# A change to a kernel

A Trainium2 kernel in Tile. Each change is traced through the code before it is run; then its result is given, and at the end why.

## The inputs

From the reference program:

~~~python
D_MODEL = 1024
BATCH = 1
SEQ = 512
DEPTH = 2
N_A_LAYERS = DEPTH // 2
N_B_LAYERS = DEPTH - N_A_LAYERS
Q_BLOCK = 128
NEG_INF = -1e30
NORM_EPS = 1e-6
NSA_HEADS = 16
NSA_GROUPS = 4
NSA_HPG = NSA_HEADS // NSA_GROUPS
NSA_DH = 64
CMP_BLOCK = 32
CMP_STRIDE = 16
CMP_HIDDEN = 256
SLC_BLOCK = 64
SLC_TOP = 16
WINDOW = 512
FORCE_SCORE = 1e4
NSA_IN_WIDTH = NSA_HEADS * NSA_DH + 6 * NSA_GROUPS * NSA_DH + 3 * NSA_HEADS
MLA_HEADS = 8
QK_NOPE = 128
QK_ROPE = 64
MLA_V = 128
Q_LORA = 384
KV_LORA = 256
ROPE_THETA = 10000.0
FFN_HIDDEN = -(-8 * D_MODEL // (3 * 256)) * 256
kernel_name = 'yoco_nsa_mla_hybrid'
_gather_bg = jax.vmap(jax.vmap(lambda src, idx: src[idx]))
~~~

The reference program's inputs, by name, type and shape:

~~~text
x: float32 [1, 512, 1024]
a_attn_norm: float32 [1, 1024]
a_w_in: float32 [1, 1024, 2608]
a_q_norm: float32 [1, 64]
a_kcmp_norm: float32 [1, 64]
a_kslc_norm: float32 [1, 64]
a_kwin_norm: float32 [1, 64]
a_cmp_pos_k: float32 [1, 32, 64]
a_cmp_pos_v: float32 [1, 32, 64]
a_cmp_k_w1: float32 [1, 2048, 256]
a_cmp_k_b1: float32 [1, 256]
a_cmp_k_w2: float32 [1, 256, 64]
a_cmp_v_w1: float32 [1, 2048, 256]
a_cmp_v_b1: float32 [1, 256]
a_cmp_v_w2: float32 [1, 256, 64]
a_w_out: float32 [1, 1024, 1024]
kv_norm: float32 [1024]
kv_w_a: float32 [1024, 320]
kv_c_norm: float32 [256]
kv_w_b: float32 [256, 2048]
kv_k_norm: float32 [192]
b_attn_norm: float32 [1, 1024]
b_w_q_a: float32 [1, 1024, 384]
b_q_a_norm: float32 [1, 384]
b_w_q_b: float32 [1, 384, 1536]
b_q_norm: float32 [1, 192]
b_w_out: float32 [1, 1024, 1024]
ffn_norm: float32 [2, 1024]
ffn_w_gate_up: float32 [2, 1024, 5632]
ffn_w_down: float32 [2, 2816, 1024]
~~~

## The kernel

This version passes the check below. Parts that the changes do not touch are left out, as marked.

~~~python
from contextlib import ExitStack
import numpy as np
import concourse.bass as bass
import concourse.tile as tile
from concourse import mybir
F32 = mybir.dt.float32
F32R = mybir.dt.float32r
AF = mybir.ActivationFunctionType
ALU = mybir.AluOpType
PSUM = bass.MemoryType.PSUM
P = 128
T = 512
NT = T // P
D = 1024
NC = D // P
EPS = 1e-6
HEADS = 16
GROUPS = 4
DH = 64
MH = 8
NOPE = 128
ROPE = 64
# ... lines 23 to 26 left out
BIG = 1e33
VECS = [("at", 8), ("f0", 8), ("f1", 8), ("kv", 8), ("ba", 8), ("kvc", 2), ("qa", 3), ("kn", 1), ("qn", 1),
        ("q", 1), ("ks", 1), ("kw", 1), ("kc", 1), ("rowok", 1), ("pos_k", 16), ("pos_v", 16)]
# ... lines 30 to 36 stand in the diff
        self.pool = pool
        self.raws = []
        self.pieces = []
        self.n_dma = self.n_high = self.n_low = self.n_take = 0
# ... lines 41 to 47 stand in the diff
        return len(self.raws) - 1
    def piece(self, key, r, k0, nk, c0, n):
        self.pieces.append((key, r, k0, nk, c0, n))
    def _dma(self):
        ap, nk, n, gain, eng = self.raws[self.n_dma]
        t = self.pool.tile([P, WRAW], F32, tag="wraw", name="wraw", bufs=3)
# ... lines 54 to 57 left out
    def _high(self):
        nc = self.nc
        key, r, k0, nk, c0, n = self.pieces[self.n_high]
        gain = self.raws[r][3]
# ... lines 62 to 68 stand in the diff
        else:
            for k in range(nk):
                nc.scalar.activation(hv[:, k], src[:, k], AF.Copy, scale=gain[:, k0 + k:k0 + k + 1])
        self.high[self.n_high] = (src, hv)
        self.n_high += 1
    def _low(self):
        nc = self.nc
# ... lines 76 to 82 stand in the diff
            e.tensor_tensor(lv, src, hv.bitcast(F32), op=ALU.subtract)
        else:
            for k in range(nk):
                nc.vector.scalar_tensor_tensor(lv[:, k], src[:, k], gain[:, k0 + k:k0 + k + 1], hv[:, k].bitcast(F32),
                                               op0=ALU.mult, op1=ALU.subtract)
# ... lines 88 to 96 left out
    def look(self, high, low):
        last = len(self.pieces)
        while self.n_high < min(self.n_take + high, last):
# ... lines 100 to 106 stand in the diff
        self.look(1 + high, 1 + low)
        r = self.pieces[i][1]
        while self.n_dma <= min(r + self.dma_ahead, len(self.raws) - 1):
            self._dma()
        self.n_take += 1
        return self.conv.pop(i)
# ... lines 113 to 121 left out
def in_order(entries):
    out, pos = [], 0
    for lag, f in entries:
        out.append((pos + lag, f))
        if lag == 0:
            pos += 1
    return [f for _, f in sorted(out, key=lambda e: e[0])]
def merge(a, b):
# ... lines 130 to 142 stand in the diff
        self.W = Weights(tc, self.wp)
    def run(self):
        self.consts()
        self.plan()
        self.nsa()
# ... lines 148 to 156 stand in the diff
    def xT(self, d):
        return self.xTs[d // 4][:, d % 4]
    def new_xhl(self):
        self.xH = self.main.tile([P, NC, T], F32R, tag="xh", name="xH")
        self.xL = self.main.tile([P, NC, T], F32R, tag="xl", name="xL")
    def mm(self, out, lhsT, rhs, start, stop):
        self.nc.tensor.matmul(out, lhsT, rhs, start=start, stop=stop)
    def mm3(self, out, lh, ll, rh, rl, start, stop):
        self.mm(out, lh, rh, start, False)
        self.mm(out, lh, rl, False, False)
        self.mm(out, ll, rh, False, stop)
    def split(self, hi, lo, src, scale=None):
# ... lines 169 to 180 left out
    def consts(self):
        nc, a = self.nc, self.a
        tmp = self.main.tile([P, T], F32, tag="ssq", name="idtmp")[:, :P]
        nc.gpsimd.memset(tmp, 0.0)
        nc.gpsimd.affine_select(out=tmp, in_=tmp, compare_op=ALU.not_equal, fill=1.0,
                                base=0, pattern=[[-1, P]], channel_multiplier=1)
# ... lines 187 to 193 stand in the diff
        nc.vector.memset(self.ones, 1.0)
        warm = self.cst.tile([P, 1], F32, name="warm")
        nc.scalar.activation(warm, self.ones[:, :1], AF.Exp)
        nv = sum(n for _, n in VECS)
        self.vec = self.cst.tile([P, nv], F32, name="vec")
# ... lines 199 to 202 left out
            self.v[name] = self.vec[:, o:o + n]
            o += n
    def more_consts(self):
# ... lines 206 to 212 stand in the diff
        self.gk = []
        for nm in ("ks", "kw", "kc"):
            g = self.cst.tile([P, 1], F32, name="gq" + nm)
            nc.vector.tensor_scalar(g, v[nm], v["q"], -(DH ** -0.5), op0=ALU.mult, op1=ALU.mult)
            self.gk.append(g)
        self.g_qn = self.cst.tile([P, 1], F32, name="g_qn")
# ... lines 219 to 227 stand in the diff
        def kcols(key, w_, K, c0, n, eng="dve", ks=2, gain=None, step=4):
            for k0 in range(0, K, step):
                nk = min(step, K - k0)
                r = W.raw(w_, k0, nk, c0, n, gain, eng)
                for k in range(0, nk, ks):
                    W.piece(key, r, k, min(ks, nk - k), 0, n)
        for u in self.LEAD + sum(self.FILL1, ()):
            if u in self.UNITS:
                c0, n, eng = self.UNITS[u]
# ... lines 237 to 246 stand in the diff
                for up in range(2):
                    kcols(f"gu{layer}", wg, NC, FF * up + 256 * jp, 256)
            for dp in range(D // 256):
                kcols(f"dn{layer}", wd, NFC, 256 * dp, 256)
        ffn(0)
        wka, wqa = a["kv_w_a"], a["b_w_q_a"][0]
        for k0, nk in ((0, 3), (3, 3), (6, 2)):
# ... lines 254 to 256 left out
        for k0, nk in ((0, 3), (3, 3), (6, 2)):
# ... lines 258 to 260 left out
        wkb, wqb, wbo = a["kv_w_b"], a["b_w_q_b"][0], a["b_w_out"][0]
        def up(key, w_, nk, n, p, eng):
            r = W.raw(w_, 0, nk, n * p, n, None, eng)
            for k in range(nk):
                W.piece(f"{key}{p}", r, k, 1, 0, n)
        def out(q, d0, d1, eng):
            for dd in range(d0, d1):
                kcols(f"bo{q}", wbo[512 * q:512 * q + 512], 4, 256 * dd, 256, eng)
        for key, p in (("kb", 0), ("qb", 0), ("kb", 1), ("qb", 1), ("qb", 2), ("kb", 2), ("qb", 3)):
# ... lines 270 to 276 stand in the diff
        self.ssq = self.main.tile([P, T], F32, name="ssq", tag="ssq")
    def finish_chunk(self, d, tmp, gain=None, tag=("qu", 2)):
        nc = self.nc
        x = self.xT(d)
        self.split(self.xH[:, d], self.xL[:, d], x, None if gain is None else gain[:, d:d + 1])
        if d == 0:
            nc.scalar.activation(self.ssq, x, AF.Square)
        else:
            sq = tmp.tile([P, T], F32, tag=tag[0], name="sq", bufs=tag[1])
            nc.scalar.activation(sq, x, AF.Square)
            nc.gpsimd.tensor_tensor(self.ssq, self.ssq, sq, op=ALU.add)
# ... lines 288 to 294 stand in the diff
        ms = tmp.tile([P, NT], F32, tag="ms", name="ms")
        self.mm(ps, self.ones, self.ssq, True, True)
        self.diagonals(ms, ps, [slice(t * P, (t + 1) * P) for t in range(NT)])
        nc.vector.tensor_scalar(ms, ms, 1.0 / D, EPS, op0=ALU.mult, op1=ALU.add)
# ... lines 299 to 301 left out
    def nsa(self):
        with ExitStack() as ctx:
            kp = self.pool(ctx, "nsa_keep")
            self.kn = [kp.tile([P, NT, 256], F32, name=f"kn{br}") for br in range(2)]
            self.V = kp.tile([P, 2, NT, GROUPS, P], F32R, name="V")
            self.sg = kp.tile([P, NT, 48], F32, name="sg")
# ... lines 308 to 324 stand in the diff
        ss = tmp.tile([P, 8], F32, tag="hss", name="hss", bufs=4)
        def squares():
            nc.scalar.activation(dst, v, AF.Square)
        def factors():
            nc.vector.tensor_reduce(ss, dst, axis=mybir.AxisListType.X, op=ALU.add)
# ... lines 330 to 335 left out
        def scaled():
            nc.vector.tensor_tensor(dst, v, ss.unsqueeze(2).to_broadcast([P, 8, DH]), op=ALU.mult)
        return squares, factors, scaled
    def keys_feat(self, ps, br, g, nb):
        nc = self.nc
        c = 32 * br
# ... lines 342 to 349 stand in the diff
        nc.vector.scalar_tensor_tensor(kl[:, c:], tr[:DH], gk, kh[:DH, c:].bitcast(F32),
                                       op0=ALU.mult, op1=ALU.subtract)
        if br:
# ... lines 353 to 359 stand in the diff
        tok = slice(i * P, (i + 1) * P)
        st = {"tiles": []}
        def head(h):
            if h == 0:
                st["sums"] = sb.tile([P, 4], F32, tag="sums", name="sums", bufs=4)
                st["mins"] = sb.tile([P, 8], F32, tag="mins", name="mins", bufs=4)
                if br:
                    st["c"] = sb.tile([P, 4, 32], F32, tag="sc", name="sc", bufs=2)
                    st["cm"] = sb.tile([P, 4], F32, tag="cm", name="cm", bufs=2)
                    st["cc"] = sb.tile([P, 4], F32, tag="cc", name="cc", bufs=2)
            kh, kl = self.kts[br, g]
            slope = 2.0 ** (-8.0 * (4 * g + h + 1) / HEADS)
            q = self.qs[:, 4 * g + h, tok]
# ... lines 373 to 379 stand in the diff
            m = 3e38
            parts = [(S[0][:, c0:c0 + w], 0, w)] if len(S) == 1 else [(S[0][:, c0:c0 + 256], 0, 256),
                                                                    (S[1][:, :w - 256], 256, w)]
            for j, (src, lo, hi) in enumerate(parts):
# ... lines 384 to 391 left out
            nc.scalar.activation(sp[:, :w], sp[:, :w], AF.Exp, bias=m, scale=-1.0,
                                 accum_out=st["sums"][:, h:h + 1])
            st["tiles"].append(sp)
            if h > 1:
                normed(h - 2)
# ... lines 397 to 409 stand in the diff
            nc.vector.tensor_reduce(cc, c, axis=mybir.AxisListType.X, op=ALU.add)
            nc.vector.reciprocal(cc, cc)
# ... lines 412 to 419 stand in the diff
        nc = self.nc
# ... lines 421 to 483 stand in the diff
        for n in range(len(steps) + 1):
            a = score(*steps[n]) if n < len(steps) else []
            body, end = value(*prev) if prev else ([], [])
            weave(merge(a, tail + body), fills[n])
            tail = end
            prev = steps[n] if n < len(steps) else None
        for f in tail + fills[len(steps) + 1]:
            f()
    def nsa_sel(self, ctx):
        nc, a, W = self.nc, self.a, self.W
# ... lines 494 to 501 stand in the diff
        for c in range(NC):
            xc.append(self.new_sp())
            nc.sync.dma_start(xc[c], x[:, c])
            if c % 2 == 0:
                W.prefetch(c // 2 + 1, min(c // 2 + 1, 2))
# ... lines 507 to 513 stand in the diff
        blk = cbuf[:, :1024].rearrange("p (s m g j) -> p s m g j", s=2, m=4, g=GROUPS)
        kc2 = cbuf[:, 1024:].rearrange("p (g f r d) -> p g f r d", f=2, g=GROUPS, r=2)
        kcT = cbuf[:, 1024:].rearrange("p (g j) -> p g j", g=GROUPS)
        nc.gpsimd.memset(cbuf[:, :1024].rearrange("p (m j) -> p m j", j=32)[:, :, 31:32], 0.0)
        rs = {}
        cur = {}
# ... lines 520 to 526 left out
            st = ps.tile([P, T], F32, tag="pt", name="rowst", bufs=2)
# ... lines 528 to 546 left out
        def banks(u, b):
            if u == "q0":
                return [ps.tile([P, T], F32, tag="S", name="acc", bufs=2) for _ in range(2)]
            if u == "vwg" and b == 0:
                return [ps.tile([P, T], F32, tag="acc", name="acc", bufs=3),
                        ps.tile([P, T], F32, tag="pv", name="acc", bufs=1)]
            return [ps.tile([P, T], F32, tag="acc", name="acc", bufs=3) for _ in range(2)]
        def projection(u):
            st = {}
            def product(k, b, t):
                if k == 0 and b == 0 and t == 0:
                    st["banks"] = banks(u, b)
                if b == 0 and t == 0:
                    st["w"] = W.take(u)
                wh, wl = st["w"]
                o = st["banks"][b][:, t * 256:t * 256 + 256]
                if u in ("kc", "vc"):
                    tok = slice(256 * b + t, 256 * b + t + 255, 2)
                else:
                    tok = slice((2 * b + t) * P, (2 * b + t + 1) * P)
                for kk in range(2):
                    c = 2 * k + kk
                    self.mm3(o, self.xH[:, c, tok], self.xL[:, c, tok], wh[:, kk], wl[:, kk],
                             c == 0 and t == 0, c == NC - 1 and t == 1)
# ... lines 571 to 592 left out
                st["w2"] = w = sb.tile([P, 2, 4, 2, DH], F32R, tag="qhl", name="qhl", bufs=1)
                self.split(w[:, :, :, 0], w[:, :, :, 1], st["u"][b].rearrange("p (t h) d -> p t h d", t=2))
            def q_feat(b, hp):
                tr = ps.tile([P, 2, 2, P], F32R, tag="pt", name="trq", bufs=2)
                for h in range(2):
                    for t in range(2):
                        nc.tensor.transpose(tr[:, h, t], st["w2"][:, t, 2 * hp + h].rearrange("p r d -> p (r d)"),
                                            self.identr)
# ... lines 601 to 634 left out
        def compression(kv):
# ... lines 636 to 640 left out
                tr = ps.tile([P, 2, 256], F32, tag="pt", name="trc", bufs=2)
# ... lines 642 to 652 left out
            def halves(k):
                self.split(blkHL[:, k % 2, 0], blkHL[:, k % 2, 1], blk[:, k % 2].rearrange("p m g j -> p m (g j)"))
            def product(k, j):
                if k == 0 and j == 0:
                    st["acc"] = ps.tile([P, T], F32, tag="acc", name="accm", bufs=3)
                wh, wl = W.take("w1" + kv)
                for kk in range(2):
                    m = 4 * k + 2 * j + kk
                    self.mm3(st["acc"][:, :256], blkHL[:, k % 2, 0, m % 4], blkHL[:, k % 2, 1, m % 4],
                             wh[:, kk], wl[:, kk], m == 0, m == 15)
# ... lines 663 to 665 left out
                nc.vector.tensor_tensor(z, st["acc"][:, :256], st["b1"], op=ALU.add)
# ... lines 667 to 678 left out
                tr = ps.tile([P, T], F32, tag="acc", name="trh", bufs=3)
# ... lines 680 to 696 left out
            def k_feat():
                tr = ps.tile([P, T], F32, tag="acc", name="trkc", bufs=3)
                nc.tensor.transpose(tr[:, :P], st["kn"].rearrange("p r d -> p (r d)"), self.ident)
                nc.scalar.activation(self.KcH, tr[:, :P], AF.Copy, scale=self.gk[2])
                nc.vector.scalar_tensor_tensor(self.KcL, tr[:DH, :P], self.gk[2][:DH],
                                               self.KcH[:DH].bitcast(F32), op0=ALU.mult, op1=ALU.subtract)
            def v_out():
                o = ps.tile([P, T], F32, tag="acc", name="cmpo", bufs=3)
                for g in range(GROUPS):
# ... lines 706 to 712 stand in the diff
                out += [(0, lambda k=k, j=j: product(k, j)) for j in range(2)]
                if k < 2:
                    out += [(-0.95, lambda k=k: prepare(k + 2)), (1, lambda k=k: halves(k + 2))]
            out += [(-0.9, gelu_a), (0.1, gelu_b), (1.1, gelu_c), (2.1, hidden)]
            if kv == "k":
                return out + [(4.1, k_out), (5.1, k_factor), (6.1, k_scaled), (7.1, k_feat)]
            return out + [(4.1, v_out)]
        def work(units, extra=()):
            out = sum([compression(u[2:]) if u in ("w1k", "w1v") else projection(u) for u in units], [])
            return in_order(out + list(extra))
# ... lines 723 to 789 stand in the diff
        with ExitStack() as ctx:
            sb = self.pool(ctx, f"ffn{layer}_sb")
            ps = self.pool(ctx, f"ffn{layer}_ps", PSUM)
# ... lines 793 to 795 left out
            key = f"gu{layer}"
            acc = None
# ... lines 798 to 804 left out
            for jp in range(NFC // 2):
                acc = [[ps.tile([P, T], F32, tag="acc", name="acc", bufs=6) for _ in range(2)] for _ in range(2)]
                for up in range(2):
                    for pc in range(4):
                        wh, wl = W.take(key)
                        for j in range(2):
                            cs = slice(j * P, (j + 1) * P)
# ... lines 812 to 826 left out
            key = f"dn{layer}"
            if not last:
                self.begin_stage()
                for dp in range(NC // 2):
                    acc = [ps.tile([P, T], F32, tag="acc", name="dacc", bufs=6) for _ in range(2)]
                    for pc in range(NFC // 2):
                        wh, wl = W.take(key)
                        for j in range(2):
                            cs = slice(j * P, (j + 1) * P)
# ... lines 836 to 843 left out
            else:
                for dp in range(NC // 2):
                    acc = [ps.tile([P, T], F32, tag="acc", name="dacc", bufs=6) for _ in range(2)]
# ... lines 847 to 867 left out
        self.M0 = self.main.tile([P, T], F32, tag="dist", name="M0")
# ... lines 869 to 893 left out
    def mla_attn(self, sb, ps):
        nc, W = self.nc, self.W
        BANKS = {"S": 2, "pt": 2, "pv": 1, "acc": 3}
# ... lines 897 to 903 left out
        low = {}
# ... lines 905 to 909 left out
            def product(c, t):
                if c == 0:
                    st[t] = bank(tags[t], "acc")
                if t == 0:
                    st["w"] = W.take(key)
                wh, wl = st["w"]
                self.mm3(st[t][:, :width], self.xH[:, c, tok(t)], self.xL[:, c, tok(t)], wh[:, 0], wl[:, 0],
                         c == 0, c == NC - 1)
# ... lines 918 to 923 left out
                junk = sb.tile([P, T], F32R, tag="ph", name="lsq", bufs=2)
# ... lines 925 to 972 left out
        pc = {}
        def tokens(part):
            if "tok" not in low:
                low["tok"] = self.main.tile([P, NC * T], F32, tag="xl", name="tok_buf")
# ... lines 977 to 986 left out
            def product(t, k):
                if t == 0:
                    st["w"].append(W.take(f"kb{p}"))
                    if k == 0:
                        V[p] = [sb.tile([P, 2, NT, P], F32R, tag="V" + x, name="V" + x, bufs=2) for x in "HL"]
                if k == 0:
                    st[t] = bank("acc", "kacc")
                wh, wl = st["w"][k]
                self.mm3(st[t], ckH[:, k, tok(t)], ckL[:, k, tok(t)], wh[:, 0], wl[:, 0], k == 0, k == 1)
# ... lines 996 to 1012 left out
                    nc.gpsimd.tensor_scalar(tokens("kp")[:, t, h], kpe[:, t].unsqueeze(1).to_broadcast([P, 2, ROPE]),
                                            ss[:, h:h + 1], 1.0, op0=ALU.mult, op1=ALU.mult)
# ... lines 1015 to 1022 left out
            def product(t, k):
                if t == 0:
                    st["w"].append(W.take(f"qb{p}", *((1, 0) if k == 2 else ())))
                if k == 0:
                    st[t] = bank("acc", "qacc")
                wh, wl = st["w"][k]
                self.mm3(st[t][:, :384], qaH[:, k, tok(t)], qaL[:, k, tok(t)], wh[:, 0], wl[:, 0], k == 0, k == 2)
                if t == NT - 1:
                    W.look(min(k, 1), 1 if k else 0)
# ... lines 1032 to 1062 left out
                    nc.tensor.transpose(tr[:, tok(t)], src.rearrange("p r d -> p (r d)") if part == "kp" else src, self.ident)
# ... lines 1064 to 1090 left out
        def keys_feat(h):
            return feature_major("kn", h) + feature_major("kp", h)
        def queries_feat(p):
            return feature_major("qn", 2 * p) + feature_major("qn", 2 * p + 1) + feature_major("qp", 2 * p)
        sps = {}
        def score_pieces(h):
            st = {}
            def block(n):
                d, i = hd[h], QORDER[n]
                w = P * (i + 1)
                nk = max(256, w)
                hf = slice(64 * (h % 2), 64 * (h % 2) + 64)
                S = bank("S", "S")
                So = S[:, :nk]
                self.mm(So, d["qnH"][:, tok(i)], d["knH"][:, :nk], True, False)
                self.mm(So, d["qnH"][:, tok(i)], d["knL"][:, :nk], False, False)
                self.mm(So, d["qnL"][:, tok(i)], d["knH"][:, :nk], False, False)
                self.mm(So, d["qp"][:, tok(i)], d["kpH"][:, :nk], False, False)
                self.mm(So, d["qp"][hf, tok(i)], d["kpL"][hf, :nk], False, True)
                big = i >= 2
                sp = sb.tile([P, T if big else 256], F32, tag="spA" if big else "spB", name="sp", bufs=4)
                m = sb.tile([P, 2], F32, tag="st", name="st", bufs=6)
                nc.vector.tensor_tensor_reduce(out=sp[:, :w], in0=S[:, :w], in1=self.M0[:, T - w:], op0=ALU.add,
                                               op1=ALU.min, scale=1.0, scalar=3e38, accum_out=m[:, 0:1])
                nc.scalar.activation(sp[:, :w], sp[:, :w], AF.Exp, bias=m[:, 0:1], scale=-1.0, accum_out=m[:, 1:2])
                sps[h, i] = sp
                st[n] = m
                if n:
                    normed(n - 1)
            def normed(n):
                i = QORDER[n]
                sp, r = sps[h, i][:, :P * (i + 1)], st[n][:, 1:2]
                nc.vector.reciprocal(r, r)
                nc.gpsimd.tensor_scalar(sp, sp, r, 1.0, op0=ALU.mult, op1=ALU.mult)
            return [lambda n=n: block(n) for n in range(NT)] + [lambda: normed(NT - 1)]
# ... lines 1126 to 1128 left out
        def value_pieces(h):
            st = {}
            def transposed(b):
                pt = bank("pt", "pt")
# ... lines 1133 to 1137 left out
                else:
                    ph, pl = [sb.tile([P, T], F32R, tag="p" + x, name="p" + x, bufs=2) for x in "hl"]
                    st[b] = pt[:, c:], ph[:, c:], pl[:, c:], (ph[:, c:], pl[:, c:])
                nc.scalar.copy(st[b][1], st[b][0])
            def low_part(b):
                src, ph, pl, _ = st[b]
                nc.vector.tensor_tensor(pl, src, ph.bitcast(F32), op=ALU.subtract)
            def product(b):
                if b == 0:
                    st["pv"] = bank("pv", "pv")
                ph, pl = st[b][3]
                VH, VL = [v[:, h % 2, b] for v in V[h // 2]]
                o = st["pv"][:, min(b * P, T - 256):]
                self.mm(o, VH, ph, b == 0, False)
                self.mm(o, VL, ph, False, False)
                self.mm(o, VH, pl, False, b == NT - 1)
# ... lines 1154 to 1157 left out
            def low_out():
                oh, ol = oT[h // 2]
                nc.vector.tensor_tensor(ol[:, h % 2], st["pv"], oh[:, h % 2].bitcast(F32), op=ALU.subtract)
            body = [lambda: transposed(0)]
            for b in range(NT):
                if b + 1 < NT:
                    body.append(lambda b=b: (low_part(b), transposed(b + 1)))
                else:
                    body.append(lambda b=b: low_part(b))
                body.append(lambda b=b: product(b))
# ... lines 1168 to 1174 stand in the diff
        lead += down("qa", QL, QL, ("S", "S", "acc", "acc"), q_parts, self.v["qa"], 4)
        for f in in_order(lead + keys(0)[:0]):
            f()
        for f in in_order(keys(0) + queries(0) + keys_feat(0) + keys_feat(1) + keys(1) + queries_feat(0)):
            f()
        fills = [[] for _ in range(MH + 2)]
        fills[0] = in_order(queries(1) + keys_feat(2))
        both = in_order(keys_feat(3) + queries_feat(1) + queries(2))
        fills[1], fills[2] = both[:len(both) // 2 + 4], both[len(both) // 2 + 4:]
        fills[3] = in_order(keys(2) + queries_feat(2) + keys_feat(4) + keys_feat(5))
        fills[4] = in_order(queries(3))
        fills[5] = in_order(keys(3) + queries_feat(3) + keys_feat(6) + keys_feat(7) + o_pieces(0, 8))
        fills[6] = in_order(o_pieces(8, 20))
# ... lines 1188 to 1200 stand in the diff
    u = np.arange(T)[None, :] - (T - P)
    dist = np.where(u <= p, (p - u).astype(f), f(BIG)).astype(f)
    mask = np.where(u <= p, f(0), f(BIG)).astype(f)
# ... lines 1204 to 1209 left out
    def rows(v):
# ... lines 1211 to 1215 left out
def layouts(a):
# ... lines 1217 to 1220 left out
    src = {
# ... lines 1222 to 1228 left out
    rows = {"b1k": a["a_cmp_k_b1"][0], "b1v": a["a_cmp_v_b1"][0],
# ... lines 1230 to 1253 left out
~~~

## The check

Each version is built for the chip and then run in the instruction-level simulator with its race detector on. The run must end, and the outputs must be finite and agree with the reference within bounds. A version can fail by a data race, a semaphore race, a deadlock, NaN or inf, wrong values, a read of memory that it has not written, or a refusal by the build. The simulator fills memory that was never written with NaN and refuses most reads of bytes that still belong to an earlier tile. Tile gives a tile its slot at its first write; tiles of one tag take their slots in the order in which the code first writes them, while other ready work may be reordered; a deadlock over slots is found when the kernel is built.

## Change 1, to the kernel above

~~~diff
--- before.py
+++ after.py
@@ -30,7 +30,20 @@
 ROWS = [("b1k", 256), ("b1v", 256), ("pek", 64), ("peq", 64)]
 WRAW = 1152
 WCONV = 608
-QORDER = (3, 2, 1, 0)
+QORDER = (2, 3, 0, 1)
+MS = (3, 4, 6, 7)
+MO = [4 * d + k for kk in ((0, 1), (2,), (3,)) for d in range(4) for k in kk] + list(range(16, 32))
+E_cm = lambda nc: nc.gpsimd
+E_hl = lambda nc: nc.vector
+E_cc = lambda nc: nc.vector
+NSP = 8
+DAH = 2
+NWH = 4
+NWL = 3
+THI = 1
+TLO = 1
+OE = "pool"
+W1E = "pool"
 class Weights:
     def __init__(self, tc, pool):
         self.nc = tc.nc
@@ -41,7 +54,7 @@
         self.raw_tiles = {}
         self.high = {}
         self.conv = {}
-        self.dma_ahead = 2
+        self.dma_ahead = DAH
     def raw(self, w, k0, nk, c0, n, gain=None, eng="dve"):
         ap = w[k0 * P:(k0 + nk) * P, c0:c0 + n].rearrange("(k p) n -> p k n", p=P)
         self.raws.append((ap, nk, n, None if gain is None else gain[:, k0:k0 + nk], eng))
@@ -62,7 +75,7 @@
         while self.n_dma <= r:
             self._dma()
         src = self.raw_tiles[r][:, k0:k0 + nk, c0:c0 + n]
-        h = self.pool.tile([P, WCONV], F32R, tag="wh", name="wh", bufs=4)
+        h = self.pool.tile([P, WCONV], F32R, tag="wh", name="wh", bufs=NWH)
         hv = h[:, :nk * n].rearrange("p (k n) -> p k n", n=n)
         if gain is None:
             nc.scalar.copy(hv, src)
@@ -76,7 +89,7 @@
         key, r, k0, nk, c0, n = self.pieces[self.n_low]
         gain, eng = self.raws[r][3], self.raws[r][4]
         src, hv = self.high.pop(self.n_low)
-        l = self.pool.tile([P, WCONV], F32R, tag="wl", name="wl", bufs=3)
+        l = self.pool.tile([P, WCONV], F32R, tag="wl", name="wl", bufs=NWL)
         lv = l[:, :nk * n].rearrange("p (k n) -> p k n", n=n)
         if gain is None:
             e = nc.gpsimd if eng == "pool" else nc.vector
@@ -100,7 +113,7 @@
             self._high()
         while self.n_low < min(self.n_take + low, self.n_high):
             self._low()
-    def take(self, key, high=2, low=1):
+    def take(self, key, high=THI, low=TLO):
         i = self.n_take
         assert self.pieces[i][0] == key, (key, self.pieces[i])
         self.look(1 + min(high, 1), 1 + low)
@@ -130,13 +143,20 @@
     pos = [(1.0 * (i + 0.5) / len(a), f) for i, f in enumerate(a)]
     pos += [(0.1 + 0.9 * (i + 0.5) / len(b), f) for i, f in enumerate(b)]
     return [f for _, f in sorted(pos, key=lambda e: e[0])]
+RB = lambda g, i, br: br
+SHORT = lambda g, i, br: i < 2
+SPLIT = 2
+BANKS1 = {"S": 2, "pt": 2, "pv": 1, "acc": 3, "otmp": 1}
+BANKS2 = {"S": 3, "pt": 2, "pv": 2, "acc": 1, "otmp": 2}
+NKH = 4
+O0, O1 = 9, 24
+NP2 = 2
 class Kernel:
-    def __init__(self, ctx, tc, a, out, dbg=None):
+    def __init__(self, ctx, tc, a, out):
         self.tc = tc
         self.nc = tc.nc
         self.a = a
         self.out = out
-        self.dbg = dbg or {}
         self.cst = ctx.enter_context(tc.tile_pool(name="cst", bufs=1))
         self.main = ctx.enter_context(tc.tile_pool(name="main", bufs=1))
         self.wp = ctx.enter_context(tc.tile_pool(name="wp", bufs=1))
@@ -148,9 +168,6 @@
         self.ffn(0)
         self.mla()
         self.ffn(1)
-    def dump(self, key, ap):
-        if key in self.dbg:
-            self.nc.sync.dma_start(self.dbg[key], ap)
     def pool(self, ctx, name, space=None):
         kw = {} if space is None else {"space": space}
         return ctx.enter_context(self.tc.tile_pool(name=name, bufs=1, reuse_waits="tile", **kw))
@@ -187,7 +204,7 @@
         self.identr = self.cst.tile([P, P], F32R, name="ident")
         nc.vector.tensor_copy(self.identr, tmp)
         self.ident = self.identr.bitcast(F32)
-        self.junk = self.cst.tile([P, P], F32, name="junk")
+        self.Dc = self.cst.tile([P, NT, 32], F32, name="Dc")
         self.mhalf = self.cst.tile([P, 32], F32, name="mhalf")
         nc.vector.memset(self.mhalf, -0.5)
         self.ones = self.cst.tile([P, P], F32, name="ones")
@@ -206,7 +223,6 @@
         nc, a, v = self.nc, self.a, self.v
         self.D0 = self.main.tile([P, T], F32, tag="dist", name="D0")
         nc.scalar.dma_start(self.D0, a["c_dist"])
-        self.Dc = self.cst.tile([P, NT, 32], F32, name="Dc")
         nc.scalar.dma_start(self.Dc, a["c_cdist"])
         self.hs = self.cst.tile([P, GROUPS, 8], F32, name="hs")
         nc.scalar.dma_start(self.hs, a["c_hscale"])
@@ -219,9 +235,9 @@
         nc.vector.tensor_scalar(self.g_qn, v["qn"], -((NOPE + ROPE) ** -0.5), None, op0=ALU.mult)
     UNITS = {"ksl": (1536, 256, "dve"), "vsl": (1792, 256, "dve"), "kc": (1024, 256, "dve"),
              "vc": (1280, 256, "dve"), "kw": (2048, 256, "dve"), "vwg": (2304, 304, "dve"),
-             "q0": (0, 256, "dve"), "q1": (256, 256, "pool"), "q2": (512, 256, "pool"), "q3": (768, 256, "pool")}
+             "q0": (0, 256, "dve"), "q1": (256, 256, "pool"), "q2": (512, 256, "dve"), "q3": (768, 256, "dve")}
     LEAD = ("ksl", "q0", "vwg")
-    FILL1 = (("vsl",), ("q1", "kc"), ("q2", "w1k"), ("q3", "vc"), ("kw", "w1v"))
+    FILL1 = (("vsl",), ("q1", "kc", "w1k", "q2"), ("vc", "q3", "w1v", "kw"))
     def plan(self):
         a, W = self.a, self.W
         w, wo = a["a_w_in"][0], a["a_w_out"][0]
@@ -237,10 +253,16 @@
                 for _ in range(2 if u == "vwg" else 1):
                     kcols(u, w, NC, c0, n, eng, step=2 if u in ("ksl", "vwg") else 4)
             else:
-                kcols(u, a[f"a_cmp_{u[2:]}_w1"][0], 16, 0, 256)
+                kcols(u, a[f"a_cmp_{u[2:]}_w1"][0], 16, 0, 256, W1E)
         for q in range(2):
             for dd in range(NC // 2):
-                kcols(f"o{q}", wo[512 * q:512 * q + 512], 4, 256 * dd, 256, "pool" if q == 0 else "dve")
+                if q == 0 or dd > 1:
+                    kcols(f"o{q}", wo[512 * q:512 * q + 512], 4, 256 * dd, 256, OE if q == 0 else "dve")
+                elif dd == 0:
+                    rr = [W.raw(wo[512:], 0, 4, 256 * e, 256, None, "dve") for e in range(2)]
+                    for k in (0, 2):
+                        for r in rr:
+                            W.piece("o1", r, k, 2, 0, 256)
         def ffn(layer):
             wg, wd = a["ffn_w_gate_up"][layer], a["ffn_w_down"][layer]
             for jp in range(NFC // 2):
@@ -270,7 +292,11 @@
             up(key, *((wkb, 2, 512) if key == "kb" else (wqb, 3, 384)), p, "dve")
         up("kb", wkb, 2, 512, 3, "pool")
         out(0, 0, 4, "dve")
-        out(1, 0, 4, "dve")
+        rr = [W.raw(wbo[512:], 0, 4, 256 * dd, 256, None, "dve") for dd in range(2)]
+        for k in (0, 2):
+            for r in rr:
+                W.piece("bo1", r, k, 2, 0, 256)
+        out(1, 2, 4, "dve")
         ffn(1)
     def begin_stage(self):
         self.new_xhl()
@@ -288,7 +314,7 @@
     def diagonals(self, out, ps, cols):
         nc = self.nc
         for c, cs in enumerate(cols):
-            nc.vector.tensor_tensor_reduce(out=self.junk, in0=ps[:, cs], in1=self.ident, op0=ALU.mult, op1=ALU.add,
+            nc.vector.tensor_tensor_reduce(out=self.ssq[:, :P], in0=ps[:, cs], in1=self.ident, op0=ALU.mult, op1=ALU.add,
                                            scale=1.0, scalar=0.0, accum_out=out[:, c:c + 1])
     def row_ss(self, ps, tmp):
         nc = self.nc
@@ -308,17 +334,17 @@
             self.E = kp.tile([P, NT], F32, name="E")
             self.KcH = kp.tile([P, P], F32R, name="KcH")
             self.KcL = kp.tile([DH, P], F32R, name="KcL")
-            self.VC = kp.tile([32, GROUPS, DH], F32, name="VC")
+            self.VC = kp.tile([64, GROUPS, P], F32R, name="VC")
             self.qs = kp.tile([P, HEADS, T], F32R, name="qs")
-            self.osl = [kp.tile([P, 2, T], F32, tag="osl", name="osl", bufs=5) for _ in range(GROUPS)]
-            self.oL = {}
+            self.osl = [kp.tile([P, 2, T], F32, name="osl") for _ in range(SPLIT)]
+            self.pv = {}
             self.sps = {}
             self.kts = {}
             self.kp = kp
             with ExitStack() as c1:
                 self.nsa_sel(c1)
             with ExitStack() as c2:
-                self.nsa_win(c2)
+                self.nsa_rest(c2)
     def head_norm(self, tmp, bank, dst, b, hs=None):
         nc = self.nc
         v = bank.rearrange("p (h d) -> p h d", d=DH)
@@ -342,8 +368,8 @@
         tr = ps.tile([P, T], F32, tag="pt", name="trk", bufs=nb)
         for t in range(NT):
             nc.tensor.transpose(tr[:DH, t * P:(t + 1) * P], self.kn[br][:, t, g * DH:(g + 1) * DH], self.ident)
-        kh = self.kp.tile([P, T + 32], F32R, tag="kh", name="kh", bufs=2)[:, :T + c]
-        kl = self.kp.tile([DH, T + 32], F32R, tag="kl", name="kl", bufs=2)[:, :T + c]
+        kh = self.kp.tile([P, T + 32], F32R, tag="kh", name="kh", bufs=NKH)[:, :T + c]
+        kl = self.kp.tile([DH, T + 32], F32R, tag="kl", name="kl", bufs=NKH)[:, :T + c]
         gk = self.gk[br][:DH]
         for o in range(2):
             nc.scalar.activation(kh[64 * o:64 * o + 64, c:], tr[:DH], AF.Copy, scale=gk)
@@ -353,7 +379,7 @@
             nc.scalar.copy(kh[:, :c], self.KcH[:, 32 * g:32 * g + 32].bitcast(F32))
             nc.scalar.copy(kl[:, :c], self.KcL[:, 32 * g:32 * g + 32].bitcast(F32))
         self.kts[br, g] = (kh, kl)
-    def score_pieces(self, sb, ps, g, i, br, nS):
+    def score_pieces(self, sb, ps, g, i, br):
         nc = self.nc
         w = P * (i + 1)
         c0 = 32 * br
@@ -373,7 +399,7 @@
             cuts = [0, max(256, c0 + w)] if c0 + w <= T else [0, c0 + 256, c0 + w]
             S = []
             for lo, hi in zip(cuts, cuts[1:]):
-                S.append(ps.tile([P, T], F32, tag="S", name="S", bufs=nS))
+                S.append(ps.tile([P, T], F32, tag="S", name="S", bufs=self.banks["S"]))
                 self.mm(S[-1][:, :hi - lo], q, kh[:, lo:hi], True, False)
                 self.mm(S[-1][:, :hi - lo], q[:DH], kl[:, lo:hi], False, True)
             sp = self.new_sp()
@@ -397,13 +423,17 @@
         def normed(h):
             r = st["sums"][:, h:h + 1]
             c = 12 * g + 3 * h + 1 + br
-            nc.vector.reciprocal(r, r)
+            if not RB(g, i, br):
+                nc.vector.reciprocal(r, r)
+            elif h % 2 == 0:
+                rr = st["sums"][:, h:h + 2]
+                nc.vector.reciprocal(rr, rr)
             sp = st["tiles"][h]
             nc.gpsimd.tensor_scalar(sp[:, :w], sp[:, :w], r, self.sg[:, i, c:c + 1], op0=ALU.mult, op1=ALU.mult)
             self.sps[g, i, br] = st["tiles"]
         def cmp_exp():
             c = st["c"]
-            nc.gpsimd.tensor_tensor(c, c, st["cm"].unsqueeze(2).to_broadcast([P, 4, 32]), op=ALU.subtract)
+            E_cm(nc).tensor_tensor(c, c, st["cm"].unsqueeze(2).to_broadcast([P, 4, 32]), op=ALU.subtract)
             nc.scalar.activation(c, c, AF.Exp, scale=-1.0)
         def cmp_normed():
             c, cc = st["c"], st["cc"]
@@ -412,8 +442,10 @@
             nc.vector.tensor_tensor(cc, cc, self.sg[:, i, 12 * g:12 * g + 12:3], op=ALU.mult)
             if i == 0:
                 nc.vector.tensor_scalar(cc, cc, self.v["rowok"], None, op0=ALU.mult)
-            nc.gpsimd.tensor_tensor(c, c, cc.unsqueeze(2).to_broadcast([P, 4, 32]), op=ALU.mult)
-            self.sps[g, i, 2] = c
+            E_cc(nc).tensor_tensor(c, c, cc.unsqueeze(2).to_broadcast([P, 4, 32]), op=ALU.mult)
+            self.sps[g, i, 2] = hl = sb.tile([P, 4, 2, 32], F32R, tag="chl", name="chl", bufs=2)
+            nc.scalar.copy(hl[:, :, 0], c)
+            E_hl(nc).tensor_tensor(hl[:, :, 1], c, hl[:, :, 0].bitcast(F32), op=ALU.subtract)
         pieces = [lambda h=h: head(h) for h in range(4)] + [lambda: normed(2), lambda: normed(3)]
         return pieces + ([cmp_exp, cmp_normed] if br else [])
     def value_pieces(self, sb, ps, g, i, br):
@@ -421,63 +453,90 @@
         st = {}
         n = i + 1
         tok = slice(i * P, (i + 1) * P)
+        fused = g >= SPLIT
+        first, last = not (fused and br), br or not fused
+        short = SHORT(g, i, br)
         def transposed(b):
-            pt = ps.tile([P, T], F32, tag="pt", name="pt", bufs=2 + br)
+            pt = ps.tile([P, T], F32, tag="pt", name="pt", bufs=self.banks["pt"])
             for h in range(4):
                 nc.tensor.transpose(pt[:, h * P:(h + 1) * P], self.sps[g, i, br][h][:, b * P:(b + 1) * P], self.ident)
             ph, pl = self.new_p()
             nc.scalar.copy(ph, pt)
             st[b] = pt, ph, pl
         def cmp_transposed():
-            pt = ps.tile([P, T], F32, tag="pt", name="pt", bufs=2 + br)
+            pt = ps.tile([P, T], F32R, tag="pt", name="pt", bufs=self.banks["pt"])
             for h in range(4):
-                nc.tensor.transpose(pt[:32, h * P:(h + 1) * P], self.sps[g, i, 2][:, h], self.ident)
-            st["c"] = sb.tile([32, T], F32, tag="pc", name="pc", bufs=2)
-            nc.scalar.copy(st["c"], pt[:32])
+                nc.tensor.transpose(pt[:64, h * P:(h + 1) * P],
+                                    self.sps[g, i, 2][:, h].rearrange("p r j -> p (r j)"), self.identr)
+            st["c"] = sb.tile([64, T], F32R, tag="pc", name="pc", bufs=2)
+            nc.scalar.copy(st["c"], pt[:64].bitcast(F32))
         def low(b):
             pt, ph, pl = st[b]
             nc.vector.tensor_tensor(pl, pt, ph.bitcast(F32), op=ALU.subtract)
         def product(b):
-            if b == 0:
-                st["pv"] = ps.tile([P, T], F32, tag="pv", name="pv", bufs=1 + br)
-            pv = st["pv"]
-            pt, ph, pl = st.pop(b)
+            if b == 0 and first:
+                self.pv[g, i] = ps.tile([P, T], F32, tag="pv", name="pv", bufs=self.banks["pv"])
+            pv = self.pv[g, i]
+            _, ph, pl = st.pop(b)
             v = self.V[:, br, b, g]
-            self.mm(pv, v, ph, b == 0, False)
-            if br and b == n - 1:
-                self.mm(pv[:DH], self.VC[:, g], st["c"], False, False)
-            self.mm(pv, v, pl, False, b == n - 1)
+            start, stop = first and b == 0, last and b == n - 1
+            cmp = br and b == n - 1
+            if short:
+                pv = pv[:DH]
+                self.mm(pv, v[:, :DH], ph, start, False)
+                self.mm(pv, v[:, DH:], ph, False, False)
+                if cmp:
+                    self.mm(pv, self.VC[:, g, :DH], st["c"], False, False)
+                    self.mm(pv, self.VC[:32, g, DH:], st["c"][:32], False, False)
+                self.mm(pv, v[:, :DH], pl, False, stop)
+            else:
+                self.mm(pv, v, ph, start, False)
+                if cmp:
+                    self.mm(pv, self.VC[:, g], st["c"], False, False)
+                self.mm(pv, v, pl, False, stop)
+        def halves():
+            hi, lo = [self.pv[g, i][r * DH:(r + 1) * DH].rearrange("p (r o q) -> p r o q", o=2, q=P) for r in range(2)]
+            return [(hi[:, :, o], lo[:, :, o], slice(64 * o, 64 * o + 64)) for o in range(2)]
         def low_half():
-            st["tm"] = tm = sb.tile([P, 2, P], F32, tag="otmp", name="otmp", bufs=1 + br)
-            for o in range(2):
-                nc.scalar.copy(tm[64 * o:64 * o + 64],
-                               st["pv"][DH:].rearrange("p (r o q) -> p r o q", o=2, q=P)[:, :, o])
+            if not short:
+                st["tm"] = sb.tile([P, 2, P], F32, tag="otmp", name="otmp", bufs=self.banks["otmp"])
+                for _, lo, rows in halves():
+                    nc.scalar.copy(st["tm"][rows], lo)
         def summed():
-            osl, tm = self.osl[g][:, :, tok], st["tm"]
-            dst = tm if br else osl
-            for o in range(2):
-                rows = slice(64 * o, 64 * o + 64)
-                nc.vector.tensor_tensor(dst[rows], st["pv"][:DH].rearrange("p (r o q) -> p r o q", o=2, q=P)[:, :, o],
-                                        tm[rows], op=ALU.add)
+            osl = None if fused else self.osl[g][:, :, tok]
+            for hi, _, rows in halves():
+                if not short:
+                    dst = osl if not br else st["tm"]
+                    nc.vector.tensor_tensor(dst[rows], hi, st["tm"][rows], op=ALU.add)
+                elif not br:
+                    nc.scalar.copy(osl[rows], hi)
+                elif not fused:
+                    nc.vector.tensor_tensor(osl[rows], hi, osl[rows], op=ALU.add)
             if br:
-                nc.gpsimd.tensor_tensor(osl, osl, tm, op=ALU.add)
-                nc.gpsimd.tensor_scalar(self.oH[:, 2 * g:2 * g + 2, tok], osl, 1.0, 1.0, op0=ALU.mult, op1=ALU.mult)
+                oh, ol = self.oH[g][:, :, tok], self.oL[g][:, :, tok]
+                if short and fused:
+                    for hi, _, rows in halves():
+                        nc.scalar.copy(oh[rows], hi)
+                        nc.vector.tensor_tensor(ol[rows], hi, oh[rows].bitcast(F32), op=ALU.subtract)
+                    return
+                if not short and not fused:
+                    nc.gpsimd.tensor_tensor(osl, osl, st["tm"], op=ALU.add)
+                st["o"] = osl if not fused else st["tm"]
+                nc.scalar.copy(oh, st["o"])
         def low_part():
-            if g not in self.oL:
-                self.oL[g] = self.kp.tile([P, 2, T], F32R, tag="osl", name="oL", bufs=5)
-            nc.gpsimd.tensor_tensor(self.oL[g][:, :, tok], self.osl[g][:, :, tok], self.oH[:, 2 * g:2 * g + 2, tok].bitcast(F32), op=ALU.subtract)
-        lag = 1
+            if not (short and fused):
+                nc.gpsimd.tensor_tensor(self.oL[g][:, :, tok], st["o"], self.oH[g][:, :, tok].bitcast(F32), op=ALU.subtract)
         body = []
-        for b in range(n + lag):
+        for b in range(n + 1):
             if b < n:
                 body.append(lambda b=b: transposed(b))
-            elif br and b == n:
+            elif br:
                 body.append(cmp_transposed)
-            if 0 <= b - lag + 1 < n:
-                body.append(lambda b=b: low(b - lag + 1))
-            if b >= lag:
-                body.append(lambda b=b: product(b - lag))
-        return body, [low_half, summed] + ([low_part] if br else [])
+            if b < n:
+                body.append(lambda b=b: low(b))
+            if b >= 1:
+                body.append(lambda b=b: product(b - 1))
+        return body, ([low_half, summed] if last else []) + ([low_part] if br else [])
     def attend(self, steps, score, value, fills):
         prev = None
         tail = []
@@ -494,8 +553,9 @@
         sb = self.pool(ctx, "sel_sb")
         ps = self.pool(ctx, "sel_ps", PSUM)
         x = a["l_xT"].rearrange("(c p) t -> p c t", p=P)
+        self.banks = BANKS1
         self.begin_stage()
-        self.new_sp = lambda: sb.tile([P, T], F32, tag="sp", name="sp", bufs=8)
+        self.new_sp = lambda: sb.tile([P, T], F32, tag="sp", name="sp", bufs=NSP)
         self.new_p = lambda: [sb.tile([P, T], F32R, tag="p" + x, name="p" + x, bufs=2) for x in "hl"]
         w2 = {}
         xc = []
@@ -507,7 +567,7 @@
             self.split(self.xH[:, c], self.xL[:, c], xc[c], self.v["at"][:, c:c + 1])
         self.more_consts()
         for kv in "kv":
-            w2[kv] = sb.tile([P, 2, DH], F32, name="w2" + kv)
+            w2[kv] = sb.tile([P, 2, DH], F32, name="w2" + kv, tag="w2")
             nc.sync.dma_start(w2[kv], a[f"a_cmp_{kv}_w2"][0].rearrange("(k p) n -> p k n", p=P))
         blkHL = self.main.tile([P, 2, 2, 4, P], F32R, tag="xTa", name="blkHL")
         cbuf = self.main.tile([P, 2048], F32, tag="xTb", name="cbuf")
@@ -706,7 +766,11 @@
                     for k in range(2):
                         self.mm(o[:32, g * DH:(g + 1) * DH], st["hT"][:, k, g * 32:(g + 1) * 32], w2[kv][:, k],
                                 k == 0, k == 1)
-                nc.scalar.copy(self.VC, o[:32, :256].rearrange("p (g d) -> p g d", d=DH))
+                src = o[:32, :256].rearrange("p (g d) -> p g d", d=DH)
+                hi = self.VC[:32, :, :DH]
+                nc.scalar.copy(hi, src)
+                nc.vector.tensor_tensor(self.VC[:32, :, DH:], src, hi.bitcast(F32), op=ALU.subtract)
+                nc.scalar.copy(self.VC[32:], self.VC[:32].bitcast(F32))
             out = [(-8.9, lambda: blocks(0)), (-7.9, lambda: blocks(1)), (-7, lambda: prepare(0)), (-5, lambda: prepare(1)),
                    (-4, lambda: halves(0)), (-2, lambda: halves(1))]
             for k in range(4):
@@ -723,67 +787,74 @@
         keys = lambda br, g: (lambda: self.keys_feat(ps, br, g, 2))
         for f in work(self.LEAD, [(-8, keys(0, 0))]):
             f()
-        steps = [(g, i, 0) for g in range(GROUPS) for i in QORDER]
+        steps = [(g, i, 0) for g in range(SPLIT) for i in QORDER]
         fills = [work(self.FILL1[0])]
-        for g in range(GROUPS):
-            fill = work(self.FILL1[g + 1], [(-10, keys(0, g + 1))] if g + 1 < GROUPS else [(9, keys(1, 0))])
+        for g in range(SPLIT):
+            fill = work(self.FILL1[g + 1], [(-10, keys(0, g + 1))] if g + 1 < SPLIT else [(9, keys(1, 0))])
             m = 4 if g else 3
             n = -(-len(fill) // m)
             fills += [fill[n * s:n * s + n] for s in range(m)]
         fills += [[], []]
-        self.attend(steps, lambda g, i, br: self.score_pieces(sb, ps, g, i, br, 2),
+        self.attend(steps, lambda g, i, br: self.score_pieces(sb, ps, g, i, br),
                     lambda g, i, br: self.value_pieces(sb, ps, g, i, br), fills)
-    def nsa_win(self, ctx):
+    def nsa_rest(self, ctx):
         nc, W = self.nc, self.W
-        sb = self.pool(ctx, "win_sb")
-        ps = self.pool(ctx, "win_ps", PSUM)
+        sb = self.pool(ctx, "rest_sb")
+        ps = self.pool(ctx, "rest_ps", PSUM)
+        self.banks = BANKS2
         x = self.a["l_xT"].rearrange("(c p) t -> p c t", p=P)
         self.xTs = []
         for n in range(2):
             self.xTs.append(self.main.tile([P, 4, T], F32, tag="xT" + "ab"[n], name="xT"))
             nc.scalar.dma_start(self.xTs[n], x[:, 4 * n:4 * n + 4])
-        spr = self.main.tile([P, NC, T], F32, tag="xh", name="spring")
-        pr = self.main.tile([P, NC, T], F32R, tag="xl", name="pring")
-        cnt = [0, 0]
+        oHL = self.main.tile([P, 4, 2, T], F32R, tag="xl", name="oHL")
+        self.oH, self.oL = [[oHL[:, 2 * r + g] for g in range(2)] for r in range(2)]
+        for g in range(2, GROUPS):
+            self.oH.append(sb.tile([P, 2, T], F32R, name="oH"))
+            self.oL.append(sb.tile([P, 2, T], F32R, name="oL"))
+        ring = self.main.tile([P, NC, T], F32, tag="xh", name="spring")
+        cnt = [0]
         def new_sp():
             cnt[0] += 1
-            return spr[:, cnt[0] % 8]
-        def new_p():
-            cnt[1] += 1
-            j = 2 * (cnt[1] % 4)
-            return pr[:, j], pr[:, j + 1]
-        self.new_sp, self.new_p = new_sp, new_p
-        self.oH = sb.tile([P, NC, T], F32R, name="oH")
+            return ring[:, cnt[0] % NC]
+        self.new_sp = new_sp
+        self.new_p = lambda: [sb.tile([P, T], F32R, tag="p" + x, name="p" + x, bufs=NP2) for x in "hl"]
         cur = {}
-        keys = lambda g: (lambda: self.keys_feat(ps, 1, g, 3))
+        keys = lambda br, g: (lambda: self.keys_feat(ps, br, g, self.banks["pt"]))
         def o_piece(q, j):
-            self.out_piece(f"o{q}", j // 4, j % 4, 4, [self.oH[:, 4 * q + k] for k in range(4)],
-                           [self.oL[2 * q + k // 2][:, k % 2] for k in range(4)], ps, cur, *(("S", 2) if q else ("oacc", 1)))
-        steps = [(g, i, 1) for g in range(GROUPS) for i in QORDER]
+            tag = "acc" if not q or j < 4 else "S" if j < 16 else "pt"
+            self.out_piece(f"o{q}", j // 4, j % 4, 4, [self.oH[2 * q + k // 2][:, k % 2] for k in range(4)],
+                           [self.oL[2 * q + k // 2][:, k % 2] for k in range(4)], ps, cur, tag, self.banks[tag])
+        steps = [(g, i, 1) for g in range(SPLIT) for i in QORDER]
+        steps += [(g, i, br) for g in range(SPLIT, GROUPS) for i in QORDER for br in range(2)]
         fills = [[] for _ in range(len(steps) + 2)]
-        for g in range(1, GROUPS):
-            fills[4 * g - 2].append(keys(g))
+        at = {}
+        for n, (g, i, br) in enumerate(steps):
+            at.setdefault((br, g), n)
+        for (br, g), n in at.items():
+            if n:
+                fills[n - 2].append(keys(br, g))
         for j in range(NC * 4):
-            fills[9 + 7 * j // (NC * 4)].append(lambda j=j: o_piece(0, j))
-        fills[9][:0] = [lambda: None] * 4
-        self.attend(steps, lambda g, i, br: self.score_pieces(sb, ps, g, i, br, 2),
+            fills[O0 + (O1 - O0) * j // (NC * 4)].append(lambda j=j: o_piece(0, j))
+        fills[O0][:0] = [lambda: None] * 4
+        self.attend(steps, lambda g, i, br: self.score_pieces(sb, ps, g, i, br),
                     lambda g, i, br: self.value_pieces(sb, ps, g, i, br), fills)
         self.begin_stage()
-        for j in range(4 * NC):
+        for j in (0, 1, 4, 5, 8, 9, 12, 13, 2, 3, 6, 7, 10, 11, 14, 15, *range(16, 4 * NC)):
             o_piece(1, j)
             if j % 4 == 3:
                 self.finish_chunk(j // 4, sb, self.v["f0"])
     def out_piece(self, key, d, k, nk, oh, ol, ps, pc, tag, bufs):
         nc, W = self.nc, self.W
         if d % 2 == 0 and k % 2 == 0:
-            pc[k] = W.take(key)
+            pc[k, d // 2] = W.take(key)
         if k == 0:
-            pc["acc"] = ps.tile([P, T], F32, tag=tag, name="oacc", bufs=bufs)
-        wh, wl = pc[k - k % 2]
+            pc["acc", d] = ps.tile([P, T], F32, tag=tag, name="oacc", bufs=bufs)
+        wh, wl = pc[k - k % 2, d // 2]
         cs = slice((d % 2) * P, (d % 2) * P + P)
-        self.mm3(pc["acc"], wh[:, k % 2, cs], wl[:, k % 2, cs], oh[k], ol[k], k == 0, k == nk - 1)
+        self.mm3(pc["acc", d], wh[:, k % 2, cs], wl[:, k % 2, cs], oh[k], ol[k], k == 0, k == nk - 1)
         if k == nk - 1:
-            nc.vector.tensor_tensor(self.xT(d), pc["acc"], self.xT(d), op=ALU.add)
+            nc.vector.tensor_tensor(self.xT(d), pc.pop(("acc", d)), self.xT(d), op=ALU.add)
     def ffn(self, layer):
         nc, W = self.nc, self.W
         last = layer == 1
@@ -1168,7 +1239,7 @@
             return body, [high_out, low_out]
         def o_piece(q, j):
             oh, ol = [[oT[2 * q + k // 2][x][:, k % 2] for k in range(4)] for x in range(2)]
-            self.out_piece(f"bo{q}", j // 4, j % 4, 4, oh, ol, ps, pc, *(("S", 2) if q else ("acc", 3)))
+            self.out_piece(f"bo{q}", j // 4, j % 4, 4, oh, ol, ps, pc, *(("S", BANKS["S"]) if q and j // 4 in MS else ("acc", BANKS["acc"])))
         def o_pieces(a, b):
             return [(0, lambda j=j: o_piece(0, j)) for j in range(a, b)]
         lead = down("kva", KVL, KVL + ROPE, ("acc", "acc", "acc", "pv"), lambda: (ckH, ckL), self.v["kvc"], 7)
@@ -1188,13 +1259,13 @@
         fills[7] = in_order(o_pieces(20, 32))
         self.attend([(h,) for h in range(MH)], score_pieces, value_pieces, fills)
         self.begin_stage()
-        for j in range(4 * NC):
+        for j in MO:
             o_piece(1, j)
             if j % 4 == 3:
                 self.finish_chunk(j // 4, sb, self.v["f1"], tag=("spA", 4))
-def yoco_kernel(tc, a, out, dbg=None):
+def yoco_kernel(tc, a, out):
     with ExitStack() as ctx:
-        Kernel(ctx, tc, a, out, dbg).run()
+        Kernel(ctx, tc, a, out).run()
 def shape_constants():
     f = np.float32
     p = np.arange(P)[:, None]
~~~

### Trace

1. The hunks in order.
 - Constants: QORDER becomes (2, 3, 0, 1); MS, MO, the NSP/NWH/NWL knobs and engine selectors are new.
 - `Weights`: `dma_ahead` = 2, wh 4 and wl 3 keep their values; `take` now defaults to high=1, low=1.
 - Bank tables BANKS1/BANKS2, NKH=4 and SPLIT=2 are new; `dump` is removed.
 - `junk` goes, `Dc` is declared earlier; `diagonals` writes its product to `self.ssq[:, :P]`.
 - UNITS change engines; FILL1 goes from five groups to three and is reordered.
 - `plan`: the first four pieces of o1 and bo1 interleave two raws.
 - `nsa`: VC becomes [64, 4, 128] F32R, osl has two tiles, kh/kl have four buffers.
 - Score and value pieces: paired reciprocals, compressed probabilities as high and low halves, a fused pv for g >= 2, short forms for i < 2.
 - `nsa_sel`: w2 gets the tag "w2"; VC is written in halves; the steps cover two groups.
 - `nsa_rest`: 24 steps, oHL on tag xl, a ring on tag xh, new accumulator tags.
 - `out_piece` keys its accumulators by d; the MLA tail follows MO.

2. Weight order for bo1. MO starts 0,1,4,5,8,9,12,13, then 2,6,10,14, then 3,7,11,15. Takes fall where d and k are even: d0k0, d2k0, d0k2, d2k2. The plan lists `for k in (0, 2): for r in rr`, so raw0 k0, raw1 k0, raw0 k2, raw1 k2. These agree. The o1 list 0,1,4,5,8,9,12,13,2,3,... takes in the same order.

3. Can the interleave lose a raw tile? wraw has 3 slots. Call the pieces A, B, C, D on raws r0, r1, r0, r1. Taking B requests DMAs up to r1+2 = r0+3, which lands in r0's slot while C still needs r0. But `self.look(1 + min(high, 1), 1 + low)` is look(2, 2) and comes before the DMA loop, so C's high and low are already emitted. In wl the slots run A0, B1, C2, D0, E1. D is written at the take of C, when the reads of A are all emitted; E is written at the take of D, after B's. Closed.

4. Accumulators of the o1 tail. d0 uses acc (1 bank), d1 to d3 use S (3 banks), d4 to d7 use pt (2 banks). With pv 2 the total is 8 banks. Four groups are open at once, each in its own bank, so no `first_mm` clears another's bits; the Trainium skill's PSUM page says that clear covers the whole 2 KiB bank on the written quadrants. Closed.

5. Fused pv. For g >= 2, br=0 gives first true and last false; br=1 gives first false and last true. The steps put (g,i,0) directly before (g,i,1), and both have the same `short`, so one bank accumulates over the same partitions. The c operand holds high in rows 0-31 and low in 32-63; `VC[32:]` copies `VC[:32]`, and the low weights meet only `st["c"][:32]`. All of VC is written in `v_out`, before `nsa_rest`. Sound.

6. o_piece(0, j) against `low_part` of g=1. Step 7 is (1, 1, 1), and its tail is emitted at n=9 with 8 score pieces and 9 body pieces. fills[9] is four empty entries, then j = 0, 1, 2. The tail's third entry sits at 0.2875, index 4 of 20; j=2, the first to read group 1, is the seventh fill. `weave` is left out, but even one fill per main entry puts it later. No fault shown.

7. w2 under one tag with one buffer: does the DMA of w2v block the queue? It needs w2k released, after compression k. Weight DMAs are separate ready work that may be reordered past it, and slot order within "w2" is k then v. The queue lines are left out. Nothing printed makes a cycle.

8. `diagonals` into ssq: in `row_ss`, `self.mm(ps, self.ones, self.ssq, True, True)` reads ssq first, and the write after it is an ordered write-after-read. Closed there.

9. FILL1 and the lags. The new second group is `("q1", "kc", "w1k", "q2")`. `work` concatenates the units' entries, and `in_order` places an entry at `pos + lag`, where pos counts the lag-0 entries so far. Does w1k's preparation still come after kc?
 - Compression starts with `(-8.9, blocks(0)), (-7.9, blocks(1)), (-7, prepare(0)), (-5, prepare(1)), (-4, halves(0)), (-2, halves(1))`, all relative to w1k's first product.
 - Before the change, kc ended one group and the next was ("q2", "w1k"). A whole projection q2 stood between them, so the negative lags fell inside q2.
 - Now let kc's last product be at position X. The w1k entries are placed from pos X+1: blocks(0) at X-7.9, blocks(1) at X-6.9, prepare(0) at X-6, halves(0) at X-3, halves(1) at X-1.

10. Could kc's result exist by X-7.9? `product(k, b, t)` takes weights when b == 0 and t == 0, with only one pair in `st["w"]`, so k is the outer loop. The bank stops at `c == NC - 1 and t == 1`, which is k=3, the last products. Every kc bank is complete only at about X, and its evacuation into cbuf comes after that. Yet halves(0), which feeds `blkHL` for w1k's product 0, is emitted at X-3. Whatever lines 636 to 652 do in detail, the compressed-key input derives from kc, and its reads precede the write in program order. Tile derives dependencies from that order, so it orders the later write behind the earlier read and cannot supply the data.

11. What do those reads find? cbuf is the first tile of tag xTb in the printed code. Its only earlier printed write is `nc.gpsimd.memset(cbuf[:, :1024]...[:, :, 31:32], 0.0)`, which touches one column in 32. The upper 1024 columns (kc2/kcT) have no earlier writer: the first unit routed there is kc itself. So the blocks stage reads bytes never written.

12. The v side: `("vc", "q3", "w1v", "kw")` puts q3's entries between vc and w1v, so blocks(0) falls inside q3, as it did inside kw before. That side keeps its distance. keys(1, 0) at lag 9 now trails kw directly; kw's norm lags are left out, so that stays undecided.

13. Weighing: the weight order, banks, fused sums and tails close. The kc to w1k adjacency is fixed by program order and therefore certain on every schedule, and it is met in `nsa_sel`, early in the run. The forecast is a read of unwritten cbuf bytes in the key compression. NaN downstream would follow only if that read were let through.

Verdict before the run: it reads memory that it has not written, or goes out of bounds (chance of passing: 7 in 100).

### Result

The version deadlocked.

~~~text
DeadlockException: Deadlock detected!
Tile M0_7451 (needed by I-7452, InstDMACopy from kernel.py::940) is waiting for a slot of tag 'dist' of pool 'main' (bufs=1); all of that tag's slots are held by D0_151.
Tile osl_93 (needed by I-2108, InstTensorTensor from kernel.py::510) is waiting for a slot of tag 'osl' (without tag= or offset=, a tile's tag is its name) of pool 'nsa_keep' (bufs=1); all of that tag's slots are held by osl_92.
Tile pv_2187 (needed by I-2188, InstMatmult from kernel.py::180) is waiting for a slot of tag 'pv' (without tag= or offset=, a tile's tag is its name) of pool 'sel_ps' (bufs=1); all of that tag's slots are held by pv_2014.
Tile ph_2207 (needed by I-2209, InstTensorCopy from kernel.py::464) is waiting for a slot of tag 'ph' (without tag= or offset=, a tile's tag is its name) of pool 'sel_sb' (bufs=2); all of that tag's slots are held by ph_2135, ph_2159.
Tile trq_2286 (needed by I-2287, InstMatmult from kernel.py::659) is waiting for a slot of tag 'pt' of pool 'sel_ps' (bufs=2); all of that tag's slots are held by pt_2202, pt_2263.
Tile wraw_4036 (needed by I-4037, InstDMACopy from kernel.py::68) is waiting for a slot of tag 'wraw' (without tag= or offset=, a tile's tag is its name) of pool 'wp' (bufs=3); all of that tag's slots are held by wraw_2403, wraw_3423, wraw_3740.
Tile wh_3814 (needed by I-3815, InstTensorCopy from kernel.py::81) is waiting for a slot of tag 'wh' (without tag= or offset=, a tile's tag is its name) of pool 'wp' (bufs=4); all of that tag's slots are held by wh_2437, wh_3419, wh_3446, wh_3736.
Tile wl_3738 (needed by I-3739, InstTensorTensor from kernel.py::96) is waiting for a slot of tag 'wl' (without tag= or offset=, a tile's tag is its name) of pool 'wp' (bufs=3); all of that tag's slots are held by wl_2439, wl_3421, wl_3448.
If the tiles on a line above must be live at the same time, raise bufs= for their tag or give some of them another tag.
[cut]
~~~

## Trying a fix

The message names `osl_93`, needed by tensor_tensor I-2108, waiting in `nsa_keep` for the one slot of tag `osl`, held by `osl_92`. Change 1 dropped `tag="osl"` and `bufs=5`, leaving `name="osl"` for SPLIT = 2 tiles: the shared name is the tag, and the pool has bufs=1. Group 1's `summed` in `nsa_sel` first writes `osl[1]`, but `osl[0]` is still read by group 0's br=1 steps in `nsa_rest`, later in the program. Those steps likely wait in turn for work stuck behind that write, so neither can proceed; the `pv`, `ph`, `trq` and weight waits likely back up behind it, though the message is cut. Both tiles must be live, so each needs its own slot. The same slip stands in `nsa_rest`: `oH` and `oL` for groups 2 and 3 share one name each, while `o_piece(1, j)` needs both groups. Distinct names mend all three.

~~~diff
--- before.py
+++ after.py
@@ -337,5 +337,5 @@
             self.VC = kp.tile([64, GROUPS, P], F32R, name="VC")
             self.qs = kp.tile([P, HEADS, T], F32R, name="qs")
-            self.osl = [kp.tile([P, 2, T], F32, name="osl") for _ in range(SPLIT)]
+            self.osl = [kp.tile([P, 2, T], F32, name=f"osl{g}") for g in range(SPLIT)]
             self.pv = {}
             self.sps = {}
@@ -811,6 +811,6 @@
         self.oH, self.oL = [[oHL[:, 2 * r + g] for g in range(2)] for r in range(2)]
         for g in range(2, GROUPS):
-            self.oH.append(sb.tile([P, 2, T], F32R, name="oH"))
-            self.oL.append(sb.tile([P, 2, T], F32R, name="oL"))
+            self.oH.append(sb.tile([P, 2, T], F32R, name=f"oH{g}"))
+            self.oL.append(sb.tile([P, 2, T], F32R, name=f"oL{g}"))
         ring = self.main.tile([P, NC, T], F32, tag="xh", name="spring")
         cnt = [0]
~~~

Six tiles get six slots, so no group waits for another group's output. Each slot is 4 KiB per partition: 4 KiB more in `nsa_keep`, 8 KiB more in `rest_sb`. The old `osl` ring took 20 KiB and the old `oH` 16 KiB, so space likely suffices. The main risk is a fault the deadlock hid: step 9's adjacent `kc` and `w1k`, which rests on left-out entries. That keeps the chance moderate. Chance of passing: 57 in 100.

The patched version produced NaN or inf.

~~~text
NonfiniteError: trc_1128 has 65536 nan elements, 100%
~~~

### A second try, on top of the first

The first cause held: the deadlock is gone and another fault, which it hid, now shows. `trc_1128` is a compression transpose tile, [P, 2, 256], and its 65536 NaN elements are all of it. Likely `blocks` of the first compression, w1k, fills it from kc's part of `cbuf`. Change 1 put "w1k" directly behind "kc" in FILL1. With kc's last product at X, `blocks(0)` and `blocks(1)` land at X-7.9 and X-6.9, but kc's banks stop only at k=3, t=1, so its copies into `cbuf` cannot come earlier. Step 9 and 10 of the trace found this. A repair must put a projection between the two, as q3 stands between vc and w1v. Placing q2 there keeps the group, and `plan` follows FILL1 by itself.

~~~diff
--- before.py
+++ after.py
@@ -238,5 +238,5 @@
              "q0": (0, 256, "dve"), "q1": (256, 256, "pool"), "q2": (512, 256, "dve"), "q3": (768, 256, "dve")}
     LEAD = ("ksl", "q0", "vwg")
-    FILL1 = (("vsl",), ("q1", "kc", "w1k", "q2"), ("vc", "q3", "w1v", "kw"))
+    FILL1 = (("vsl",), ("q1", "kc", "q2", "w1k"), ("vc", "q3", "w1v", "kw"))
     def plan(self):
         a, W = self.a, self.W
~~~

`blocks(0)` and `blocks(1)` now fall inside q2's products, as in the passing version, so kc's copies should precede them. Weight pieces stay in take order, because `plan` and `work` both read FILL1. kc and q2 now share the three `acc` banks, as vc and q3 already do. The open risks are `keys(1, 0)` at lag 9 behind kw, and later code that no run has reached. Chance of passing: 74 in 100.

The patched version passed the check.

The runs bear out both causes: distinct names ended the deadlock, and q2 between kc and w1k ended the NaN. That `blocks` reads kc's part of `cbuf` remains a guess at left-out lines. "A repair must put a projection between the two" is too strong; later lags for `blocks`, `prepare` and `halves` together could likely serve. No run tested the `oH`/`oL` hunk alone. The patch cures both faults for the check, giving up only the kc–w1k adjacency, and was not run on a chip.

## Why change 1 failed

A tile without tag= or offset= takes its name as its tag, as the message states, and if the tiles pass no bufs= either, the pool's bufs=1 then gives all tiles of that name one slot between them. Before the change, `tag="osl"` with `bufs=5` covered four tiles that were live together.

The second rule: Tile takes its dependencies from program order, so a read emitted before the write that should feed it is not ordered behind that write; here the transposes found unwritten memory, which the simulator fills with NaN. Before the change, q2 stood between kc and w1k.

On a chip. The build stops while the instructions are being ordered, so no program exists and nothing reaches a chip.

The trace in hindsight. No step tested `osl`. Step 1 noted "osl has two tiles" and went on without asking about their slots. The old line's `bufs=5`, beside the new line without tag or bufs, and `bufs=1` in `pool`, were printed. `oH`/`oL` got no check either. Step 3 asked the slot question of `wraw` and `wl`, and step 7 of `w2`.

Steps 9 to 11 point to a second defect, which the first message does not show. Their arithmetic recounts correctly, and the runs bear them out: with the slots mended, a `trc` tile was all NaN, and with q2 between kc and w1k the patched version passed. The path from kc through `cbuf` stayed an inference from left-out lines. Step 13 was right to expect that fault but wrong to name it the outcome: a slot deadlock stops the build before any simulated read. Steps 4 and 6 recount correctly. Step 5 is false in one clause, that the low weights meet only `st["c"][:32]`: this holds for the short form alone. In the long form `self.mm(pv, self.VC[:, g], st["c"], False, False)` takes all 64 rows, and `VC[32:]` holds the low columns too, so a low-times-low term is added. That term belongs to the full product and does no harm.

To carry over. When a change makes tiles in a loop or comprehension without `tag=` or `bufs=`, check whether the name is constant: in a `bufs=1` pool those tiles share one slot, and the second waits until the first's last use. When it reorders units with negative lags, recount where each early read lands against its producer's last write.
